# A change to a kernel

A Trainium2 kernel in Tile for eight cores. Each change is traced through the code before it is run; then its result is given, and at the end why.

## The inputs

From the reference program:

~~~python
D_MODEL = 1024
BATCH = 1
SEQ = 1024
DEPTH = 2
GRID_W = 64
CTX_LEN = 256
N_MIXERS = 4
ATT_HEADS = 8
ATT_DK = 64
ATT_DV = 2 * ATT_DK
ATT_QK_WIDTH = ATT_HEADS * 2 * ATT_DK
ATT_WIDTH = ATT_HEADS * ATT_DV
Q_BLOCK = 128
ROPE_BASE = 10000.0
CONF_WIDTH = D_MODEL
CONF_KW = 31
SC_WIDTH = D_MODEL
SC_KW = 3
POOL_WIDTH = D_MODEL
POOL_WINDOWS = (2, 4, 8, 16)
POOL_GROUP = POOL_WIDTH // len(POOL_WINDOWS)
DEEPNORM_ALPHA = (2 * DEPTH) ** 0.25
DEEPNORM_BETA = (8 * DEPTH) ** -0.25
LN_EPS = 1e-5
kernel_name = "hybrid_interleaved_diffusion_block"
_drawn_inputs = setup_float32
def setup_float32(seed: int = 0) -> dict:
    key = jax.random.key(0)
    ks = iter(jax.random.split(key, 64))
    nrm = lambda shape, s: jax.random.normal(next(ks), shape, jnp.float32) * s
    nA, nB, nC, nD = (_layers_of_kind(k) for k in range(N_MIXERS))
    D = D_MODEL
    return {
        "x": nrm((BATCH, SEQ, D), 1.0),
        "c": nrm((BATCH, D), 1.0),
        "ctx": nrm((BATCH, CTX_LEN, D), 1.0),
        "c_ctx": nrm((D,), 1.0),
        "mod_w": nrm((DEPTH, D, 3 * D), D ** -0.5),
        "mod_b": nrm((DEPTH, 3 * D), 0.02),
        "ln_g": 1.0 + nrm((DEPTH, D), 0.05),
        "ln_b": nrm((DEPTH, D), 0.02),
        "attn_w_in": nrm((nA, D, 2 * ATT_QK_WIDTH + 2 * ATT_WIDTH), D ** -0.5),
        "attn_w_out": nrm((nA, ATT_WIDTH, D), ATT_WIDTH ** -0.5 * DEEPNORM_BETA),
        "attn_lambda_q1": nrm((nA, ATT_DK), 0.1),
        "attn_lambda_k1": nrm((nA, ATT_DK), 0.1),
        "attn_lambda_q2": nrm((nA, ATT_DK), 0.1),
        "attn_lambda_k2": nrm((nA, ATT_DK), 0.1),
        "attn_subln_g": 1.0 + nrm((nA, ATT_DV), 0.05),
        "conf_w_in": nrm((nB, D, 3 * CONF_WIDTH), D ** -0.5),
        "conf_dw_w": nrm((nB, CONF_KW, CONF_WIDTH), CONF_KW ** -0.5),
        "conf_dw_b": nrm((nB, CONF_WIDTH), 0.02),
        "conf_ln_g": 1.0 + nrm((nB, CONF_WIDTH), 0.05),
        "conf_ln_b": nrm((nB, CONF_WIDTH), 0.02),
        "conf_w_out": nrm((nB, CONF_WIDTH, D), CONF_WIDTH ** -0.5 * DEEPNORM_BETA),
        "sc_w_in": nrm((nC, D, 4 * SC_WIDTH), D ** -0.5),
        "sc_conv_w": nrm((nC, SC_KW, SC_WIDTH), SC_KW ** -0.5),
        "sc_w_out": nrm((nC, SC_WIDTH, D), SC_WIDTH ** -0.5 * DEEPNORM_BETA),
        "pool_w_in": nrm((nD, D, 2 * POOL_WIDTH), D ** -0.5),
        "pool_w_group": nrm((nD, len(POOL_WINDOWS), POOL_GROUP, POOL_GROUP), POOL_GROUP ** -0.5),
        "pool_scale": 1.0 + nrm((nD, POOL_WIDTH), 0.1),
        "pool_w_out": nrm((nD, POOL_WIDTH, D), POOL_WIDTH ** -0.5 * DEEPNORM_BETA),
    }
def setup_float32(seed=0):
    import zlib
    import numpy as np
    out = dict(_drawn_inputs(seed))
    spreads = {}
    factors = {'mod_b': 5.643,
     'attn_lambda_q1': 200.0,
     'attn_lambda_q2': 45.952,
     'attn_lambda_k2': 23.464,
     'attn_subln_g': 8.0,
     'conf_dw_b': 8.0,
     'conf_ln_g': 8.0,
     'conf_ln_b': 29.984}
    for name, (base, spread) in spreads.items():
        noise = np.random.default_rng([zlib.crc32(name.encode()), seed]).standard_normal(out[name].shape)
        drawn = base * np.exp(spread * noise) if base else spread * noise
        out[name] = __import__('jax').numpy.asarray(drawn.astype(out[name].dtype))
    for name, factor in factors.items():
        out[name] = (out[name] * factor).astype(out[name].dtype)
    return out
def setup_inputs():
    return {k: jnp.asarray(v).astype(jnp.bfloat16) for k, v in setup_float32(0).items()}
~~~

## The kernel

This version passes the check below.

~~~python
import math
import numpy as np
import ml_dtypes
import concourse.bass as bass
from concourse import mybir
from concourse.libnrt import logical_to_physical_core_id, get_dma_mask_from_physical
BF = mybir.dt.bfloat16
F32 = mybir.dt.float32
AF = mybir.ActivationFunctionType
OP = mybir.AluOpType
AX = mybir.AxisListType
G = [list(range(8))]
W8 = ("core_a", "core_b", "hbm")
ALPHA = math.sqrt(2.0)
EPS = 1e-5
def input_shard_spec():
    return {
        "x": (None, W8, None),
        "ctx": (None, W8, None),
        "mod_w": (None, None, W8),
        "mod_b": (None, W8),
        "conf_dw_w": (None, None, W8),
        "conf_dw_b": (None, W8),
    }
def _consts():
    bf = ml_dtypes.bfloat16
    t = np.arange(1024)
    inv = 1.0 / (10000.0 ** (np.arange(0, 32, 2, dtype=np.float32) / 32))
    ar = (t // 64)[:, None] * inv[None]
    ac = (t % 64)[:, None] * inv[None]
    ang = np.concatenate([ar, ar, ac, ac], -1).astype(np.float32)
    cos = np.concatenate([np.cos(ang).T] * 2, 0)
    sin = np.concatenate([np.sin(ang).T] * 2, 0)
    rm = np.zeros((128, 128), np.float32)
    for b in range(0, 128, 32):
        for i in range(16):
            rm[b + 16 + i, b + i] = -1.0
            rm[b + i, b + 16 + i] = 1.0
    e4 = np.zeros((128, 32), np.float32)
    for p in range(128):
        e4[p, p % 32] = 1.0
    msk = np.zeros((128, 4), np.float32)
    sel = np.zeros((128, 8), np.float32)
    for p in range(31):
        msk[p, p % 4] = 0.5
        sel[p, p // 4] = 1.0
    cb = np.concatenate([np.eye(128), rm, e4, msk, sel, np.ones((128, 128))], 1).astype(bf)
    cf = np.concatenate([np.eye(128), np.ones((128, 128))], 1).astype(np.float32)
    return cb, cf, cos.astype(bf), sin.astype(bf)
def kernel(tc, ins, outs):
    nc = tc.nc
    out = outs[0]
    pid = nc.partition_id()
    cbn, cfn, cosn, sinn = _consts()
    d_cb = nc.inline_tensor(cbn, "k_cb")
    d_cf = nc.inline_tensor(cfn, "k_cf")
    d_cos = nc.inline_tensor(cosn, "k_cos")
    d_sin = nc.inline_tensor(sinn, "k_sin")
    with tc.sbuf_pool(name="sb", bufs=1) as sb, tc.sbuf_pool(name="wk", bufs=2) as wk, \
            tc.psum_pool(name="ps", bufs=1) as pp, \
            tc.manual_schedule(engines={mybir.EngineType.PE, mybir.EngineType.DVE, mybir.EngineType.Activation}):
        def S(shape, dt, name, tag=None):
            return sb.tile(shape, dt, name=name, tag=tag or name)
        def big():
            return pp.tile([128, 1024], F32, name="big", tag="big", bufs=2)
        def av(name):
            return pp.tile([128, 512], F32, name=name, tag="av", bufs=3)
        def misc(shape, dt):
            return pp.tile(shape, dt, name="misc", tag="misc", bufs=1)
        ld = nc.sync.dma_start
        xo = S([128, 1024], BF, "xo")
        co = S([32, 1024], BF, "co")
        crow = S([16, 128], BF, "crow")
        cb = S([128, 428], BF, "cb")
        cf = S([128, 256], F32, "cf")
        warm = S([128, 512], BF, "warm")
        nc.vector.memset(warm[:], 0.0)
        mw0 = S([128, 8, 384], BF, "mw0", "mw")
        mb = S([1, 2, 384], BF, "mb")
        nc.scalar.dma_start(out=crow[0:8, :], in_=ins["c"].rearrange("o (k p) -> (o k) p", p=128))
        nc.scalar.dma_start(out=crow[8:16, :], in_=ins["c_ctx"].rearrange("(k p) -> k p", p=128))
        ld(out=xo[:], in_=ins["x"][0])
        ld(out=cb[:], in_=d_cb[:])
        ld(out=co[:], in_=ins["ctx"][0])
        ld(out=mw0[:], in_=ins["mod_w"][0].rearrange("(k p) n -> p k n", p=128))
        ld(out=mb[:], in_=ins["mod_b"].rearrange("(o l) n -> o l n", o=1))
        wact = S([1, 1], F32, "wact")
        nc.scalar.activation(wact[:], warm[0:1, 0:1], AF.Tanh)
        def fill(n):
            fp_ = pp.tile([128, 512], F32, name="fill", tag="misc", bufs=1)
            for _ in range(n):
                nc.tensor.matmul(fp_[:], lhsT=warm[:, 0:128], rhs=warm[:], start=True, stop=True)
        fill(5)
        wi = ins["attn_w_in"][0].rearrange("(k p) n -> p k n", p=128)
        wvz = S([128, 8, 256], BF, "wvz")
        wa = [S([128, 8, 128], BF, f"wa{j}") for j in range(2)]
        ld(out=wa[0][:], in_=wi[:, :, bass.ds(pid * 128, 128)])
        ident = cb[:, 0:128]
        rm = cb[:, 128:256]
        e4 = cb[:, 256:288]
        msk = cb[0:32, 288:292]
        sel = cb[0:32, 292:300]
        onesb = cb[:, 300:428]
        identf = cf[:, 0:128]
        onesf = cf[:, 128:256]
        mm = nc.tensor.matmul
        negh = S([128, 1], F32, "negh")
        nc.gpsimd.memset(negh[:], -0.5)
        def tr(o, i, idn):
            mm(o, lhsT=i, rhs=idn, start=True, stop=True, is_transpose=True)
        xT = S([128, 8, 160], BF, "xT")
        def xtr(j):
            tps = pp.tile([128, 2, 160], BF, name="tps", tag="av", bufs=3)
            for i in range(2):
                k = 2 * j + i
                tr(tps[:, i, 0:128], xo[:, 128 * k:128 * k + 128], ident)
                tr(tps[:, i, 128:160], co[:, 128 * k:128 * k + 128], cb[0:32, 0:32])
            nc.vector.tensor_copy(xT[:, 2 * j:2 * j + 2, :], tps[:])
        xtr(0)
        cth = S([16, 128], F32, "cth")
        nc.scalar.activation(cth[:], crow[:], AF.Tanh, scale=0.5)
        csl = S([16, 128], BF, "csl")
        nc.vector.scalar_tensor_tensor(csl[:], cth[:], 1.0, crow[:], op0=OP.add, op1=OP.mult)
        ctp = misc([128, 16], BF)
        tr(ctp[:], csl[:], cb[0:16, 0:16])
        cT = S([128, 2, 8], BF, "cT")
        nc.vector.tensor_scalar_mul(cT[:].rearrange("p a b -> p (a b)"), ctp[:], 0.5)
        xal = S([128, 4, 8, 2, 160], BF, "xal", "xal")
        xall = [xal[:, j] for j in range(4)]
        colev = []
        def modcol(l, mw):
            mps = misc([128, 3, 2], F32)
            for i in range(3):
                cs = slice(128 * i, 128 * i + 128)
                for k in range(8):
                    mm(mps[:, i, :], lhsT=mw[:, k, cs], rhs=cT[:, :, k], start=(i == 0 and k == 0), stop=False, skip_group_check=True)
                mm(mps[:, i, :], lhsT=mb[0:1, l, cs], rhs=onesb[0:1, 0:2], start=False, stop=True, skip_group_check=True)
            col = S([128, 6], F32, f"mcol{l}")
            colev.append(nc.vector.tensor_copy(col[:].rearrange("p (a b) -> p a b", a=3), mps[:]))
            return col
        for j in range(1, 4):
            xtr(j)
        col0 = modcol(0, mw0)
        fill(7)
        mcr = [S([128, 24, 2], F32, f"modc{l}") for l in range(2)]
        with tc.collective(replica_groups=G, shared_outs=[xal[:], mcr[0][:]], sems=5) as cc:
            def agx(j):
                return cc.remote_dma_broadcast_einops(xall[j], xT[:, 2 * j:2 * j + 2, :], remote_sem=cc.sems[j],
                                                      repeat="R p k f -> S p R k f")
            n0 = agx(0)
            nr = cc.remote_dma_broadcast_einops(mcr[0][:].rearrange("p (r i) w -> p r (i w)", i=3), col0[:], remote_sem=cc.sems[4], repeat="R p f -> S p R f")
            fence0 = cc.wait_inc(cc.sems[0], n0, acquire=[xall[0]], block_collective=True)
            n1, n2, n3 = agx(1), agx(2), agx(3)
            cc.wait_inc(cc.sems[4], nr, acquire=[mcr[0][:]])
            cc.wait_inc(cc.sems[1], n1, acquire=[xall[1]])
            cc.wait_inc(cc.sems[2], n2, acquire=[xall[2]])
            fence1 = cc.wait_inc(cc.sems[3], n3, acquire=[xall[3]])
        def after(inst, fence):
            tc.add_manual_dep(inst.ins, fence.ins.name, mybir.DependencyInfo(mybir.DependencyClass.Sync, mybir.DependencyReason.DATA))
        def ldl(fence, **kw):
            after(nc.sync.dma_start(**kw), fence)
        ldl(colev[0], out=wa[1][:], in_=wi[:, :, bass.ds(pid * 128 + 1024, 128)])
        for j in (2, 3):
            ldl(fence1, out=wvz[:, :, 128 * (j - 2):128 * (j - 2) + 128], in_=wi[:, :, bass.ds(pid * 128 + j * 1024, 128)])
        mw1 = S([128, 8, 384], BF, "mw1", "mw")
        ldl(fence1, out=mw1[:], in_=ins["mod_w"][1].rearrange("(k p) n -> p k n", p=128))
        cos = S([128, 1024], BF, "cos")
        sin = S([128, 1024], BF, "sin")
        ldl(fence1, out=cos[:], in_=d_cos[:])
        ldl(fence1, out=sin[:], in_=d_sin[:])
        ldl(fence1, out=cf[:], in_=d_cf[:])
        def modcols(l):
            sc = mcr[l]
            nc.vector.tensor_scalar_add(sc[:, 8:16, :], sc[:, 8:16, :], 1.0)
            return sc
        def gate_fold(l, w, mc):
            gc = S([128, 8], F32, f"gatec{l}")
            nc.vector.tensor_scalar_mul(gc[:], mc[:, 16:24, 0], (0.25 if l else 1.0) / ALPHA)
            gd = S([128, 8, 128], BF, f"gated{l}", "gated")
            for k in range(8):
                nc.vector.tensor_scalar_mul(gd[:, k, :], ident, gc[:, k:k + 1])
            gr = S([128, 1024], BF, f"gater{l}", "gater")
            for h in range(2):
                ps = misc([128, 512], F32)
                mm(ps[:], lhsT=onesb, rhs=gd[:, 4 * h:4 * h + 4, :].rearrange("p a b -> p (a b)"), start=True, stop=True)
                nc.vector.tensor_copy(gr[:, 512 * h:512 * h + 512], ps[:])
            if w is None:
                return gr
            for k in range(8):
                nc.vector.tensor_mul(w[:, k, :], w[:, k, :], gr[:])
        mc0 = modcols(0)
        hx = [S([128, 1024], BF, f"hx{k}") for k in range(8)]
        hc = [S([128, 256], BF, f"hc{k}") for k in range(8)]
        for k in range(8):
            xa = xall[k // 2]
            nc.vector.tensor_scalar(hx[k][:].rearrange("p (r f) -> p r f", r=8), xa[:, :, k % 2, 0:128],
                                    mc0[:, 8 + k, 0:1], mc0[:, k, 0:1], op0=OP.mult, op1=OP.add)
            nc.scalar.activation(hc[k][:].rearrange("p (r f) -> p r f", r=8), xa[:, :, k % 2, 128:160], AF.Identity,
                                 scale=mc0[:, 8 + k, 1:2], bias=mc0[:, k, 1:2])
        qps, kps, kcps = big(), big(), av("kcps")
        for kk in (range(0, 2), range(2, 4), range(4, 6), range(6, 8)):
            for ps, w in ((qps, wa[0]), (kps, wa[1])):
                for k in kk:
                    for h in range(2):
                        mm(ps[:, 512 * h:512 * h + 512], lhsT=w[:, k, :], rhs=hx[k][:, 512 * h:512 * h + 512],
                           start=(k == 0), stop=(k == 7))
            for k in kk:
                mm(kcps[:, 0:256], lhsT=wa[1][:, k, :], rhs=hc[k][:], start=(k == 0), stop=(k == 7))
        qz = [[S([128, 512], BF, f"q{m}{h}") for h in range(2)] for m in range(2)]
        for h in range(2):
            nc.gpsimd.memset(qz[0][h][64:128, :], 0.0)
            nc.gpsimd.memset(qz[1][h][0:64, :], 0.0)
        lq = S([64, 4], BF, "lq")
        for j, n in enumerate(["attn_lambda_q1", "attn_lambda_k1", "attn_lambda_q2", "attn_lambda_k2"]):
            ldl(fence1, out=lq[:, j:j + 1], in_=ins[n].rearrange("o p -> p o"))
        sg = S([128, 128], BF, "sg")
        ldl(fence1, out=sg[:], in_=ins["attn_subln_g"][0].partition_broadcast(128))
        vrow = S([33, 128], BF, "vrow")
        ldl(fence1, out=vrow[0:8, :], in_=ins["conf_ln_g"].rearrange("o (k p) -> (o k) p", p=128))
        ldl(fence1, out=vrow[8:16, :], in_=ins["conf_ln_b"].rearrange("o (k p) -> (o k) p", p=128))
        ldl(fence1, out=vrow[16:24, :], in_=ins["ln_g"][0:1].rearrange("o (k p) -> (o k) p", p=128))
        ldl(fence1, out=vrow[24:32, :], in_=ins["ln_b"][0:1].rearrange("o (k p) -> (o k) p", p=128))
        ldl(fence1, out=vrow[32:33, :], in_=ins["conf_dw_b"][:])
        wcr = S([32, 128], BF, "wcr")
        nc.vector.memset(wcr[:], 0.0)
        ldl(fence1, out=wcr[0:31, :], in_=ins["conf_dw_w"][0])
        wo = S([128, 8, 1024], BF, "wo")
        ldl(fence1, out=wo[:], in_=ins["attn_w_out"][0].rearrange("(k p) n -> p k n", p=128))
        rq_ps = {}
        kTs = [S([128, 512], BF, "kT0"), S([128, 512], BF, "kT1"), S([128, 256], BF, "kTc")]
        qbs = {}
        def evac(which, h):
            qb = wk.tile([128, 512], BF, name="qb", bufs=4)
            nc.scalar.copy(qb[:], (qps if which == "q" else kps)[:, 512 * h:512 * h + 512])
            qbs[which, h] = qb
        def rope(which, h, ps):
            sl = slice(512 * h, 512 * h + 512)
            qb = qbs[which, h]
            mm(ps[:], lhsT=rm, rhs=qb[:], start=True, stop=True)
            t1 = wk.tile([128, 512], BF, name="t1")
            t2 = wk.tile([128, 512], BF, name="t2")
            nc.vector.tensor_mul(t1[:], qb[:], cos[:, sl])
            nc.vector.tensor_mul(t2[:], ps[:], sin[:, sl])
            if which == "q":
                nc.vector.tensor_add(qz[0][h][0:64, :], t1[0:64, :], t2[0:64, :])
                nc.vector.tensor_add(qz[1][h][64:128, :], t1[64:128, :], t2[64:128, :])
            else:
                nc.vector.tensor_add(kTs[h][:], t1[:], t2[:])
        vts = [S([128, 2, 129], BF, f"vt{p}") for p in range(5)]
        for p in range(5):
            nc.gpsimd.memset(vts[p][:, :, 128:129], 1.0)
        gz = S([128, 8, 128], F32, "gz")
        sg4 = S([128, 128], F32, "sg4")
        def vz(p, ps):
            for i in range(2):
                t = 2 * p + i
                for k in range(8):
                    mm(ps[:, 256 * i:256 * i + 256], lhsT=hx[k][:, 128 * t:128 * t + 128], rhs=wvz[:, k, :],
                       start=(k == 0), stop=(k == 7))
            pv = ps[:].rearrange("p (a b) -> p a b", a=2)
            th = wk.tile([128, 2, 128], F32, name="th")
            nc.scalar.activation(th[:], pv[:, :, 128:256], AF.Tanh, scale=0.5)
            nc.vector.tensor_copy(vts[p][:, :, 0:128], pv[:, :, 0:128])
            nc.vector.scalar_tensor_tensor(gz[:, 2 * p:2 * p + 2, :], th[:], 1.0, pv[:, :, 128:256],
                                           op0=OP.add, op1=OP.mult)
            nc.gpsimd.tensor_tensor(out=gz[:, 2 * p:2 * p + 2, :], in0=gz[:, 2 * p:2 * p + 2, :],
                                    in1=sg4[:].unsqueeze(1).to_broadcast([128, 2, 128]), op=OP.mult)
        def vctx():
            ps = misc([128, 512], F32)
            for i in range(2):
                for k in range(8):
                    mm(ps[:, 128 * i:128 * i + 128], lhsT=hc[k][:, 128 * i:128 * i + 128], rhs=wvz[:, k, 0:128],
                       start=(k == 0), stop=(k == 7))
            nc.vector.tensor_copy(vts[4][:, :, 0:128], ps[:, 0:256].rearrange("p (a b) -> p a b", a=2))
        wc = []
        rowb = []
        W = {}
        def rsqrt_(dst, var, eps):
            n = dst.shape[1]
            ve = wk.tile([128, 4], F32, name="ve")
            nc.vector.tensor_scalar_add(ve[:, 0:n], var, eps)
            nc.gpsimd.tensor_tensor(out=dst, in0=ve[:, 0:n], in1=negh[:].to_broadcast([128, n]), op=OP.pow)
        def prep_mod1():
            col1 = modcol(1, mw1)
            with tc.collective(replica_groups=G, shared_outs=[mcr[1][:]], sems=1) as cc:
                n = cc.remote_dma_broadcast_einops(mcr[1][:].rearrange("p (r i) w -> p r (i w)", i=3), col1[:],
                                                   remote_sem=cc.sems[0], repeat="R p f -> S p R f")
                fence2 = cc.wait_inc(cc.sems[0], n, acquire=[mcr[1][:]])
            wci = ins["conf_w_in"][0].rearrange("(k p) n -> p k n", p=128)
            for k in range(8):
                w = S([128, 3072], BF, f"wc{k}")
                ldl(fence2, out=w[:], in_=wci[:, k, :])
                wc.append(w)
            for nm in ("ln_g", "ln_b"):
                t = S([128, 1024], BF, f"{nm}0")
                ldl(fence2, out=t[:], in_=ins[nm][0].partition_broadcast(128))
                rowb.append(t)
            W["fence2"] = fence2
        def load_wco():
            wco = S([128, 8, 1024], BF, "wco", "xal")
            ldl(W["fence2"], out=wco[:], in_=ins["conf_w_out"][0].rearrange("(k p) n -> p k n", p=128))
            W["wco"] = wco
        evac("q", 0)
        evac("k", 0)
        evac("q", 1)
        evac("k", 1)
        nc.scalar.copy(kTs[2][:], kcps[:, 0:256])
        nc.vector.tensor_scalar_mul(sg4[:], sg[:], 0.4)
        vz(0, av("vz"))
        rope("q", 0, av("rq"))
        rope("k", 0, av("rq"))
        vz(1, av("vz"))
        def prep_lambda():
            lpf = S([64, 2], F32, "lpf")
            nc.vector.tensor_mul(lpf[:, 0:1], lq[:, 0:1], lq[:, 1:2])
            nc.vector.tensor_mul(lpf[:, 1:2], lq[:, 2:3], lq[:, 3:4])
            lps = misc([128, 2], F32)
            mm(lps[:], lhsT=onesf[0:64, :], rhs=lpf[:], start=True, stop=True)
            le = S([128, 2], F32, "le")
            nc.scalar.activation(le[:], lps[:], AF.Exp)
            nlam = S([128, 1], F32, "nlam")
            nc.vector.scalar_tensor_tensor(nlam[:], le[:, 1:2], -0.2, le[:, 0:1], op0=OP.add, op1=OP.subtract)
            W["nlam"] = nlam
        def prep_vec():
            mc1 = modcols(1)
            vps = misc([128, 33], BF)
            tr(vps[:], vrow[:], cb[0:33, 0:33])
            vcol = S([128, 33], F32, "vcol")
            nc.vector.tensor_copy(vcol[:], vps[:])
            acol = S([128, 8], F32, "acol")
            bcol = S([128, 8], F32, "bcol")
            nc.vector.tensor_mul(acol[:], vcol[:, 16:24], mc1[:, 8:16, 0])
            nc.vector.tensor_mul(bcol[:], vcol[:, 24:32], mc1[:, 8:16, 0])
            nc.vector.tensor_add(bcol[:], bcol[:], mc1[:, 0:8, 0])
            W["mc1"], W["vcol"], W["acol"], W["bcol"] = mc1, vcol, acol, bcol
        def prep_conv():
            wrep = S([32, 4, 4, 32], BF, "wrep")
            nc.gpsimd.tensor_tensor(out=wrep[:], in0=wcr[:].rearrange("p (g c) -> p g c", g=4).unsqueeze(2).to_broadcast([32, 4, 4, 32]),
                                    in1=msk.unsqueeze(1).unsqueeze(3).to_broadcast([32, 4, 4, 32]), op=OP.mult)
            wps = misc([128, 32], F32)
            for g in range(4):
                mm(wps[:, 8 * g:8 * g + 8], lhsT=wrep[:, g].rearrange("p s c -> p (s c)"), rhs=sel, start=True, stop=True)
            wcol = S([128, 32], BF, "wcol")
            nc.vector.tensor_copy(wcol[:], wps[:])
            w4 = S([128, 32, 32], BF, "w4")
            nc.gpsimd.tensor_tensor(out=w4[:], in0=wcol[:].unsqueeze(2).to_broadcast([128, 32, 32]),
                                    in1=e4.unsqueeze(1).to_broadcast([128, 32, 32]), op=OP.mult)
            u4 = S([128, 4, 1056], BF, "u4", "mw")
            nc.gpsimd.memset(u4[:, :, 0:16], 0.0)
            nc.gpsimd.memset(u4[:, :, 1036:1056], 0.0)
            W["w4"], W["u4"] = w4, u4
        def gfold(l, key, ks):
            def f():
                w = wo if l == 0 else W["wco"]
                for k in ks:
                    nc.vector.tensor_mul(w[:, k, :], w[:, k, :], W[key][:])
            return f
        def post0():
            tp = misc([128, 4, 128], BF)
            for i in range(4):
                tr(tp[:, i, :], ys[i][:], ident)
            nc.vector.tensor_copy(yT[:, 0:4, :], tp[:])
        ys = [S([128, 128], BF, f"ys{i}") for i in range(4)]
        hooks = {(0, 0): lambda: rope("k", 1, misc([128, 512], F32)), (0, 1): lambda: vz(2, misc([128, 512], F32)),
                 (0, 2): prep_mod1, (0, 3): lambda: vz(3, misc([128, 512], F32)), (0, 4): lambda: (vctx(), load_wco()),
                 (0, 5): lambda: rope("q", 1, misc([128, 512], F32)), (0, 6): prep_lambda,
                 (0, 7): lambda: W.update(gr0=gate_fold(0, None, mc0)), (0, 8): prep_conv,
                 (1, 2): post0, (1, 3): gfold(0, "gr0", (0, 1)), (1, 4): gfold(0, "gr0", (2, 3)), (1, 5): gfold(0, "gr0", (4, 5)),
                 (1, 6): gfold(0, "gr0", (6, 7)), (1, 7): prep_vec, (1, 8): lambda: W.update(gr1=gate_fold(1, None, W["mc1"]))}
        yT = S([128, 8, 128], BF, "yT")
        for qh in range(2):
            qs = slice(512 * qh, 512 * qh + 512)
            accs = [av(f"acc{b}") for b in range(3)]
            def slot(i):
                return accs[i // 3][:, 129 * (i % 3):129 * (i % 3) + 129]
            pts = {}
            def score(kt):
                sp = big()
                ks = slice(128 * (kt % 4), 128 * (kt % 4) + 128)
                kt_ = kTs[kt // 4]
                mm(sp[:, 0:512], lhsT=kt_[:, ks], rhs=qz[0][qh][:], start=True, stop=True)
                mm(sp[:, 512:1024], lhsT=kt_[:, ks], rhs=qz[1][qh][:], start=True, stop=True)
                p = wk.tile([128, 1024], BF, name="pexp", bufs=4)
                nc.scalar.activation(p[:], sp[:], AF.Exp, scale=0.125)
                pts[kt] = p
            score(0)
            for kt in range(10):
                if kt < 9:
                    score(kt + 1)
                if (qh, kt) in hooks:
                    hooks[qh, kt]()
                p = pts[kt]
                for i in range(8):
                    mm(slot(i), lhsT=p[:, 512 * (i % 2) + 128 * (i // 2):512 * (i % 2) + 128 * (i // 2) + 128],
                       rhs=vts[kt // 2][:, kt % 2, :], start=(kt == 0 and i % 3 == 0), stop=(kt == 9), skip_group_check=True)
            if qh == 0:
                asb = S([128, 9, 129], F32, "asb")
                for b in range(3):
                    nb = 3 if b < 2 else 2
                    (nc.scalar.copy if b == 1 else nc.vector.tensor_copy)(
                        asb[:, 3 * b:3 * b + nb, :], accs[b][:, 0:129 * nb].rearrange("p (a c) -> p a c", c=129))
                def slot(i):
                    return asb[:, i, :]
            lr = S([128, 8], F32, f"lr{qh}")
            for b in range(3):
                nb = 3 if b < 2 else 2
                src = asb[:, 3 * b:3 * b + nb, :] if qh == 0 else accs[b][:, 0:129 * nb].rearrange("p (a c) -> p a c", c=129)
                nc.vector.reciprocal(lr[:, 3 * b:3 * b + nb], src[:, :, 128])
            lm = S([128, 4], F32, f"lm{qh}")
            nc.vector.tensor_scalar_mul(lm[:], lr[:].rearrange("p (a b) -> p a b", b=2)[:, :, 1], W["nlam"][:])
            o = S([128, 4, 128], F32, f"o{qh}")
            ss = S([128, 4], F32, f"ss{qh}")
            rs = S([128, 4], F32, f"rs{qh}")
            t0s = []
            for i in range(4):
                t0 = wk.tile([128, 128], F32, name="t0", bufs=4)
                if qh == 0:
                    nc.vector.tensor_scalar_mul(t0[:], slot(2 * i)[:, 0:128], lr[:, 2 * i:2 * i + 1])
                else:
                    nc.scalar.activation(t0[:], slot(2 * i)[:, 0:128], AF.Copy, scale=lr[:, 2 * i:2 * i + 1])
                t0s.append(t0)
            if qh == 1:
                fill(12)
            for pr in range(2):
                for i in (2 * pr, 2 * pr + 1):
                    nc.vector.scalar_tensor_tensor(o[:, i, :], slot(2 * i + 1)[:, 0:128], lm[:, i:i + 1], t0s[i][:],
                                                   op0=OP.mult, op1=OP.add)
                for i in (2 * pr, 2 * pr + 1):
                    jk = wk.tile([128, 128], F32, name="jk")
                    nc.vector.scalar_tensor_tensor(jk[:], o[:, i, :], 1.0 / 128, o[:, i, :], op0=OP.mult, op1=OP.mult,
                                                   accum_out=ss[:, i:i + 1])
                rsqrt_(rs[:, 2 * pr:2 * pr + 2], ss[:, 2 * pr:2 * pr + 2], EPS)
            if qh == 0:
                for i in range(4):
                    nc.vector.scalar_tensor_tensor(ys[i][:], o[:, i, :], rs[:, i:i + 1], gz[:, i, :], op0=OP.mult, op1=OP.mult)
            else:
                tp = misc([128, 4, 128], BF)
                for i in range(4):
                    y = wk.tile([128, 128], BF, name="y")
                    nc.vector.scalar_tensor_tensor(y[:], o[:, i, :], rs[:, i:i + 1], gz[:, 4 + i, :], op0=OP.mult, op1=OP.mult)
                    tr(tp[:, i, :], y[:], ident)
                nc.vector.tensor_copy(yT[:, 4:8, :], tp[:])
        yA = S([128, 8, 128], BF, "yA", "xT")
        with tc.collective(replica_groups=G, shared_outs=[yA[:]], sems=1) as cc:
            n = cc.remote_dma_broadcast_einops(yA[:], yT[:], remote_sem=cc.sems[0], rearrange="R p S f -> S p R f")
            fence3 = cc.wait_inc(cc.sems[0], n, acquire=[yA[:]])
        vcol, acol, bcol, w4, u4 = W["vcol"], W["acol"], W["bcol"], W["w4"], W["u4"]
        g0r, b0r = rowb
        g1r = S([128, 1024], BF, "ln_g1", "cos")
        b1r = S([128, 1024], BF, "ln_b1", "sin")
        ldl(fence3, out=g1r[:], in_=ins["ln_g"][1].partition_broadcast(128))
        ldl(fence3, out=b1r[:], in_=ins["ln_b"][1].partition_broadcast(128))
        wco = W["wco"]
        gfold(1, "gr1", range(6))()
        xps = [av("xp0"), av("xp1")]
        for h in range(2):
            mm(xps[h][:], lhsT=ident, rhs=xo[:, 512 * h:512 * h + 512], start=True, stop=False)
        fill(3)
        st0 = S([128, 2, 6], F32, "st0")
        for h in range(2):
            for k in range(8):
                mm(xps[h][:], lhsT=yA[:, k, :], rhs=wo[:, k, 512 * h:512 * h + 512], start=False, stop=(k == 7))
            nc.vector.bn_stats(st0[:, h, :], xps[h][:])
        fill(7)
        mv0 = S([128, 2], F32, "mv0")
        nc.vector.bn_aggr(mv0[:], st0[:])
        nmu0 = S([128, 1], F32, "nmu0")
        rst0 = S([128, 1], F32, "rst0")
        rsqrt_(rst0[:], mv0[:, 1:2], EPS / (ALPHA * ALPHA))
        nc.vector.tensor_scalar_mul(nmu0[:], mv0[:, 0:1], -1.0)
        xc = [S([128, 512], BF, f"xc{h}", f"wa{h}") for h in range(2)]
        nc.scalar.activation(xc[0][:], xps[0][:], AF.Identity, bias=nmu0[:])
        nc.vector.tensor_scalar(xc[1][:], xps[1][:], mv0[:, 0:1], None, op0=OP.subtract)
        dg0 = S([128, 128], BF, "dg0")
        nc.vector.tensor_scalar_mul(dg0[:], ident, rst0[:])
        h1 = [S([128, 128], BF, f"h1_{k}") for k in range(8)]
        tps2 = [big(), big()]
        for k in range(8):
            mm(tps2[k % 2][:, 128 * (k // 2):128 * (k // 2) + 128], lhsT=xc[k // 4][:, 128 * (k % 4):128 * (k % 4) + 128],
               rhs=dg0[:], start=(k < 2), stop=True, skip_group_check=True)
        for k in range(8):
            src = tps2[k % 2][:, 128 * (k // 2):128 * (k // 2) + 128]
            if k % 2:
                nc.scalar.activation(h1[k][:], src, AF.Identity, scale=acol[:, k:k + 1], bias=bcol[:, k:k + 1])
            else:
                nc.vector.tensor_scalar(h1[k][:], src, acol[:, k:k + 1], bcol[:, k:k + 1], op0=OP.mult, op1=OP.add)
        gfold(1, "gr1", (6, 7))()
        x1 = S([128, 1024], BF, "x1", "hx1")
        for h in range(2):
            nc.scalar.activation(x1[:, 512 * h:512 * h + 512], xc[h][:], AF.Copy, scale=rst0[:])
        nc.gpsimd.tensor_tensor(out=x1[:], in0=x1[:], in1=g0r[:], op=OP.mult)
        nc.gpsimd.tensor_tensor(out=x1[:], in0=x1[:], in1=b0r[:], op=OP.add)
        uT = S([128, 8, 128], BF, "uT", "hx2")
        for j in range(2):
            ga = av("ga")
            gg = av("gg")
            for dst, base in ((gg, 1024), (ga, 0)):
                for i in range(4):
                    c0 = base + 128 * (4 * j + i)
                    for k in range(8):
                        mm(dst[:, 128 * i:128 * i + 128], lhsT=wc[k][:, c0:c0 + 128], rhs=h1[k][:], start=(k == 0), stop=(k == 7))
            th = wk.tile([128, 512], F32, name="thg", tag="th")
            nc.scalar.activation(th[:], gg[:], AF.Tanh, scale=0.5)
            nc.vector.scalar_tensor_tensor(uT[:, 4 * j:4 * j + 4, :].rearrange("p a b -> p (a b)"), th[:], 1.0, ga[:],
                                           op0=OP.add, op1=OP.mult)
        with tc.collective(replica_groups=G, shared_outs=[u4[:]], sems=1) as cc:
            n = 0
            for s in range(4):
                dst = u4[32 * s:32 * s + 32, :, 15 - s:15 - s + 1024].rearrange("c g (R f) -> c g R f", R=8)
                n += cc.remote_dma_broadcast_einops(dst, uT[:], remote_sem=cc.sems[0],
                                                    rearrange="R (g c) S f -> S c g R f", sizes={"g": 4})
            cc.wait_inc(cc.sems[0], n, acquire=[u4[:]])
        zs = S([128, 8, 128], BF, "zs", "hx3")
        for j in range(2):
            gg = av("zz")
            for i in range(4):
                c0 = 2048 + 128 * (4 * j + i)
                for k in range(8):
                    mm(gg[:, 128 * i:128 * i + 128], lhsT=wc[k][:, c0:c0 + 128], rhs=h1[k][:], start=(k == 0), stop=(k == 7))
            th = wk.tile([128, 512], F32, name="thz", tag="th")
            nc.scalar.activation(th[:], gg[:], AF.Tanh, scale=0.5)
            nc.vector.scalar_tensor_tensor(zs[:, 4 * j:4 * j + 4, :].rearrange("p a b -> p (a b)"), th[:], 1.0, gg[:],
                                           op0=OP.add, op1=OP.mult)
        cv = S([128, 8, 128], BF, "cv", "hx4")
        for h in range(2):
            cps = av("conv")
            if h == 0:
                sq = S([128, 8, 128], BF, "sq", "hx6")
            for j in range(8):
                for g in range(4):
                    mm(cps[32 * g:32 * g + 32, :], lhsT=w4[:, 8 * g + j, :], rhs=u4[:, g, 512 * h + 4 * j:512 * h + 4 * j + 512],
                       start=(j == 0), stop=(j == 7), tile_position=(0, 32 * g), skip_group_check=True)
            hs = slice(4 * h, 4 * h + 4)
            nc.scalar.activation(cv[:, hs, :].rearrange("p a b -> p (a b)"), cps[:], AF.Identity, bias=vcol[:, 32:33])
            nc.vector.tensor_mul(sq[:, hs, :], cv[:, hs, :], cv[:, hs, :])
        fill(4)
        stp = misc([128, 8, 2], F32)
        for k in range(8):
            for a, src in enumerate((cv, sq)):
                mm(stp[:, k, a:a + 1], lhsT=src[:, k, :], rhs=onesb[:, 0:1], start=(k == 0 and a == 0), stop=True,
                   skip_group_check=True)
        stl = S([128, 8, 2], F32, "stl")
        nc.vector.tensor_copy(stl[:], stp[:])
        fill(5)
        ct = S([128, 8, 128], BF, "ct", "hx5")
        sta = S([128, 8, 2], F32, "sta")
        with tc.collective(replica_groups=G, shared_outs=[ct[:], sta[:]], sems=2) as cc:
            n = cc.remote_dma_broadcast_einops(ct[:], cv[:], remote_sem=cc.sems[0], rearrange="R p S f -> S p R f")
            n2 = cc.remote_dma_broadcast_einops(sta[:], stl[:], remote_sem=cc.sems[1], rearrange="R p S f -> S p R f")
            cc.wait_inc(cc.sems[1], n2, acquire=[sta[:]])
            cc.wait_inc(cc.sems[0], n, acquire=[ct[:]])
        me = S([128, 2], F32, "me")
        nc.vector.tensor_reduce(me[:], sta[:].rearrange("p r a -> p a r"), axis=AX.X, op=OP.add)
        nm2 = S([128, 1], F32, "nm2")
        nc.vector.scalar_tensor_tensor(nm2[:], me[:, 0:1], -1.0 / 1024 / 1024, me[:, 0:1], op0=OP.mult, op1=OP.mult)
        va = S([128, 1], F32, "va")
        nc.vector.scalar_tensor_tensor(va[:], me[:, 1:2], 1.0 / 1024, nm2[:], op0=OP.mult, op1=OP.add)
        rst = S([128, 2], F32, "rst")
        rsqrt_(rst[:, 0:1], va[:], EPS)
        nc.vector.scalar_tensor_tensor(rst[:, 1:2], me[:, 0:1], -1.0 / 1024, rst[:, 0:1], op0=OP.mult, op1=OP.mult)
        bps = misc([128, 256], F32)
        for a in range(2):
            mm(bps[:, 128 * a:128 * a + 128], lhsT=rst[:, a:a + 1].to_broadcast([128, 128]), rhs=identf, start=(a == 0),
               stop=True, skip_group_check=True)
        bst = S([128, 2, 128], BF, "bst")
        nc.vector.tensor_copy(bst[:].rearrange("p a b -> p (a b)"), bps[:])
        y2 = S([128, 8, 128], BF, "y2", "hx7")
        n1 = S([128, 8, 128], BF, "n1", "wvz")
        thv = S([128, 8, 128], F32, "thv", "gz")
        fps = [av("fp0"), av("fp1")]
        for h in range(2):
            mm(fps[h][:], lhsT=ident, rhs=x1[:, 512 * h:512 * h + 512], start=True, stop=False)
        fill(6)
        for h in range(2):
            sl = slice(4 * h, 4 * h + 4)
            nc.vector.tensor_mul(n1[:, sl, :], ct[:, sl, :], bst[:, 0:1, :].to_broadcast([128, 4, 128]))
            nc.vector.tensor_add(n1[:, sl, :], n1[:, sl, :], bst[:, 1:2, :].to_broadcast([128, 4, 128]))
            for k in range(4 * h, 4 * h + 4):
                nc.vector.tensor_scalar(n1[:, k, :], n1[:, k, :], vcol[:, k:k + 1], vcol[:, 8 + k:9 + k], op0=OP.mult, op1=OP.add)
            nc.scalar.activation(thv[:, sl, :], n1[:, sl, :], AF.Tanh, scale=0.5)
            t3 = wk.tile([128, 4, 128], BF, name="t3")
            nc.vector.tensor_mul(t3[:], n1[:, sl, :], zs[:, sl, :])
            nc.vector.scalar_tensor_tensor(y2[:, sl, :], thv[:, sl, :], 1.0, t3[:], op0=OP.add, op1=OP.mult)
        for kk in (range(4), range(4, 8)):
            for h in range(2):
                sl = slice(512 * h, 512 * h + 512)
                for k in kk:
                    mm(fps[h][:], lhsT=y2[:, k, :], rhs=wco[:, k, sl], start=False, stop=(k == 7))
        st1 = S([128, 2, 6], F32, "st1")
        for h in range(2):
            nc.vector.bn_stats(st1[:, h, :], fps[h][:])
        mv1 = S([128, 2], F32, "mv1")
        nc.vector.bn_aggr(mv1[:], st1[:])
        rst1 = S([128, 1], F32, "rst1")
        rsqrt_(rst1[:], mv1[:, 1:2], EPS / (ALPHA * ALPHA))
        xf = S([128, 1024], BF, "xf", "asb")
        tf = S([128, 512], F32, "tf", "hx2")
        nc.vector.scalar_tensor_tensor(tf[:], fps[0][:], mv1[:, 0:1], g1r[:, 0:512], op0=OP.subtract, op1=OP.mult)
        nmr1 = S([128, 1], F32, "nmr1")
        nc.vector.scalar_tensor_tensor(nmr1[:], mv1[:, 0:1], -1.0, rst1[:], op0=OP.mult, op1=OP.mult)
        nc.vector.scalar_tensor_tensor(xf[:, 0:512], tf[:], rst1[:], b1r[:, 0:512], op0=OP.mult, op1=OP.add)
        xh = S([128, 512], BF, "xh", "hx3")
        nc.scalar.activation(xh[:], fps[1][:], AF.Identity, scale=rst1[:], bias=nmr1[:])
        nc.vector.tensor_mul(xh[:], xh[:], g1r[:, 512:1024])
        nc.vector.tensor_add(xf[:, 512:1024], xh[:], b1r[:, 512:1024])
        NP = 4
        CW = 1024 // NP
        with tc.collective(replica_groups=G, shared_outs=[wo[:]], sems=NP) as cc:
            for arm in tc.SwitchCoreId([mybir.EngineType.Pool], n=128):
                me_ = arm.logical % 8
                base = arm.logical - me_
                ph = logical_to_physical_core_id(base)
                msk_ = get_dma_mask_from_physical(int(arm), ph)
                if me_ == 0:
                    cc.wait_entry_barrier(synchronizes=[wo[:]])
                    tot = sum(bin(get_dma_mask_from_physical(logical_to_physical_core_id(base + r), ph)).count("1")
                              for r in range(1, 8))
                    for i in range(NP):
                        cc.wait_inc(cc.sems[i], tot, acquire=[wo[:, :, CW * i:CW * i + CW]])
                else:
                    for i in range(NP):
                        cs = slice(CW * i, CW * i + CW)
                        cc.remote_dma(wo[:, me_, cs], xf[:, cs], remote_sem=cc.sems[i], pid=ph % 8,
                                      routing_id=arm.pa.rid, dma_engine_mask=msk_)
        nc.scalar.dma_start(out=out[0, 0:128, :], in_=xf[:])
        for i in range(NP):
            cs = slice(CW * i, CW * i + CW)
            nc.sync.dma_start(out=out[0, 128:1024, cs].rearrange("(r p) f -> p r f", p=128), in_=wo[:, 1:8, cs])
~~~

## The check

Each version is built for the chip and then run in the instruction-level simulator with its race detector on. The run must end, and the outputs must be finite and agree with the reference within bounds. A version can fail by a data race, a semaphore race, a deadlock, NaN or inf, wrong values, a read of memory that it has not written, or a refusal by the build. The simulator fills memory that was never written with NaN and refuses most reads of bytes that still belong to an earlier tile. Tile gives a tile its slot at its first write; tiles of one tag take their slots in the order in which the code first writes them, while other ready work may be reordered; a deadlock over slots is found when the kernel is built.

## Change 1, to the kernel above

~~~diff
--- before.py
+++ after.py
@@ -65,7 +65,10 @@
             return pp.tile([128, 1024], F32, name="big", tag="big", bufs=2)
         def av(name):
             return pp.tile([128, 512], F32, name=name, tag="av", bufs=3)
+        pre = [True]
         def misc(shape, dt):
+            if pre[0]:
+                return pp.tile(shape, dt, name="avm", tag="av", bufs=3)
             return pp.tile(shape, dt, name="misc", tag="misc", bufs=1)
         ld = nc.sync.dma_start
         xo = S([128, 1024], BF, "xo")
@@ -134,14 +137,15 @@
                 cs = slice(128 * i, 128 * i + 128)
                 for k in range(8):
                     mm(mps[:, i, :], lhsT=mw[:, k, cs], rhs=cT[:, :, k], start=(i == 0 and k == 0), stop=False, skip_group_check=True)
-                mm(mps[:, i, :], lhsT=mb[0:1, l, cs], rhs=onesb[0:1, 0:2], start=False, stop=True, skip_group_check=True)
+                lastmm = mm(mps[:, i, :], lhsT=mb[0:1, l, cs], rhs=onesb[0:1, 0:2], start=False, stop=True, skip_group_check=True)
             col = S([128, 6], F32, f"mcol{l}")
-            colev.append(nc.vector.tensor_copy(col[:].rearrange("p (a b) -> p a b", a=3), mps[:]))
+            colev.append(lastmm)
+            nc.vector.tensor_copy(col[:].rearrange("p (a b) -> p a b", a=3), mps[:])
             return col
         for j in range(1, 4):
             xtr(j)
         col0 = modcol(0, mw0)
-        fill(7)
+        fill(4)
         mcr = [S([128, 24, 2], F32, f"modc{l}") for l in range(2)]
         with tc.collective(replica_groups=G, shared_outs=[xal[:], mcr[0][:]], sems=5) as cc:
             def agx(j):
@@ -149,9 +153,9 @@
                                                       repeat="R p k f -> S p R k f")
             n0 = agx(0)
             nr = cc.remote_dma_broadcast_einops(mcr[0][:].rearrange("p (r i) w -> p r (i w)", i=3), col0[:], remote_sem=cc.sems[4], repeat="R p f -> S p R f")
-            fence0 = cc.wait_inc(cc.sems[0], n0, acquire=[xall[0]], block_collective=True)
+            cc.wait_inc(cc.sems[4], nr, acquire=[mcr[0][:]], block_collective=True)
             n1, n2, n3 = agx(1), agx(2), agx(3)
-            cc.wait_inc(cc.sems[4], nr, acquire=[mcr[0][:]])
+            fence0 = cc.wait_inc(cc.sems[0], n0, acquire=[xall[0]])
             cc.wait_inc(cc.sems[1], n1, acquire=[xall[1]])
             cc.wait_inc(cc.sems[2], n2, acquire=[xall[2]])
             fence1 = cc.wait_inc(cc.sems[3], n3, acquire=[xall[3]])
@@ -286,6 +290,9 @@
                 n = cc.remote_dma_broadcast_einops(mcr[1][:].rearrange("p (r i) w -> p r (i w)", i=3), col1[:],
                                                    remote_sem=cc.sems[0], repeat="R p f -> S p R f")
                 fence2 = cc.wait_inc(cc.sems[0], n, acquire=[mcr[1][:]])
+            wco = S([128, 8, 1024], BF, "wco", "xal")
+            ldl(fence2, out=wco[:], in_=ins["conf_w_out"][0].rearrange("(k p) n -> p k n", p=128))
+            W["wco"] = wco
             wci = ins["conf_w_in"][0].rearrange("(k p) n -> p k n", p=128)
             for k in range(8):
                 w = S([128, 3072], BF, f"wc{k}")
@@ -296,20 +303,12 @@
                 ldl(fence2, out=t[:], in_=ins[nm][0].partition_broadcast(128))
                 rowb.append(t)
             W["fence2"] = fence2
-        def load_wco():
-            wco = S([128, 8, 1024], BF, "wco", "xal")
-            ldl(W["fence2"], out=wco[:], in_=ins["conf_w_out"][0].rearrange("(k p) n -> p k n", p=128))
-            W["wco"] = wco
         evac("q", 0)
         evac("k", 0)
         evac("q", 1)
         evac("k", 1)
         nc.scalar.copy(kTs[2][:], kcps[:, 0:256])
         nc.vector.tensor_scalar_mul(sg4[:], sg[:], 0.4)
-        vz(0, av("vz"))
-        rope("q", 0, av("rq"))
-        rope("k", 0, av("rq"))
-        vz(1, av("vz"))
         def prep_lambda():
             lpf = S([64, 2], F32, "lpf")
             nc.vector.tensor_mul(lpf[:, 0:1], lq[:, 0:1], lq[:, 1:2])
@@ -361,12 +360,33 @@
                 tr(tp[:, i, :], ys[i][:], ident)
             nc.vector.tensor_copy(yT[:, 0:4, :], tp[:])
         ys = [S([128, 128], BF, f"ys{i}") for i in range(4)]
-        hooks = {(0, 0): lambda: rope("k", 1, misc([128, 512], F32)), (0, 1): lambda: vz(2, misc([128, 512], F32)),
-                 (0, 2): prep_mod1, (0, 3): lambda: vz(3, misc([128, 512], F32)), (0, 4): lambda: (vctx(), load_wco()),
-                 (0, 5): lambda: rope("q", 1, misc([128, 512], F32)), (0, 6): prep_lambda,
-                 (0, 7): lambda: W.update(gr0=gate_fold(0, None, mc0)), (0, 8): prep_conv,
-                 (1, 2): post0, (1, 3): gfold(0, "gr0", (0, 1)), (1, 4): gfold(0, "gr0", (2, 3)), (1, 5): gfold(0, "gr0", (4, 5)),
-                 (1, 6): gfold(0, "gr0", (6, 7)), (1, 7): prep_vec, (1, 8): lambda: W.update(gr1=gate_fold(1, None, W["mc1"]))}
+        vz(0, av("vz"))
+        rope("q", 0, av("rq"))
+        rope("k", 0, av("rq"))
+        vz(1, av("vz"))
+        prep_mod1()
+        rope("k", 1, av("rq"))
+        vz(2, av("vz"))
+        rope("q", 1, av("rq"))
+        prep_lambda()
+        prep_conv()
+        vz(3, av("vz"))
+        W["gr0"] = gate_fold(0, None, mc0)
+        vctx()
+        pre[0] = False
+        hooks = {(0, 7): prep_vec, (0, 8): lambda: W.update(gr1=gate_fold(1, None, W["mc1"])),
+                 (1, 3): post0}
+        for i in range(8):
+            hooks[1, i + 1 if i < 2 else i + 2] = gfold(0, "gr0", (i,))
+        for i in range(4):
+            hooks[0, 3 + i] = gfold(0, "gr0", (i,))
+        hooks[1, 1] = gfold(0, "gr0", (4, 5))
+        hooks[1, 4] = gfold(0, "gr0", (6, 7))
+        for i in range(4):
+            hooks[1, 5 + i] = gfold(1, "gr1", (i,))
+        hooks.pop((1, 2), None)
+        hooks.pop((1, 9), None)
+        hooks[0, 7] = prep_vec
         yT = S([128, 8, 128], BF, "yT")
         for qh in range(2):
             qs = slice(512 * qh, 512 * qh + 512)
@@ -451,7 +471,7 @@
         ldl(fence3, out=g1r[:], in_=ins["ln_g"][1].partition_broadcast(128))
         ldl(fence3, out=b1r[:], in_=ins["ln_b"][1].partition_broadcast(128))
         wco = W["wco"]
-        gfold(1, "gr1", range(6))()
+        gfold(1, "gr1", (4, 5, 6, 7))()
         xps = [av("xp0"), av("xp1")]
         for h in range(2):
             mm(xps[h][:], lhsT=ident, rhs=xo[:, 512 * h:512 * h + 512], start=True, stop=False)
@@ -484,7 +504,6 @@
                 nc.scalar.activation(h1[k][:], src, AF.Identity, scale=acol[:, k:k + 1], bias=bcol[:, k:k + 1])
             else:
                 nc.vector.tensor_scalar(h1[k][:], src, acol[:, k:k + 1], bcol[:, k:k + 1], op0=OP.mult, op1=OP.add)
-        gfold(1, "gr1", (6, 7))()
         x1 = S([128, 1024], BF, "x1", "hx1")
         for h in range(2):
             nc.scalar.activation(x1[:, 512 * h:512 * h + 512], xc[h][:], AF.Copy, scale=rst0[:])
~~~

### Trace

1. The hunks in order.
 - `misc` returns a tile of PSUM tag "av" (3 banks) while `pre[0]` is True; afterwards it returns tag "misc" (1 bank).
 - `modcol` appends the last bias matmul to `colev` in place of the DVE copy. `fill(7)` becomes `fill(4)`.
 - In the first collective, `block_collective=True` moves from the wait on `sems[0]` to the wait on `sems[4]`.
 - The `wco` load (SBUF tag "xal") moves into `prep_mod1`, and `load_wco` is removed.
 - `vz`, `rope`, `prep_mod1`, `prep_lambda`, `prep_conv`, `gate_fold(0, ...)` and `vctx` leave the hooks for a straight run before the attention loop. The hook table is rebuilt.
 - `gfold(1, "gr1", ...)` is split between hooks (1,5) to (1,8) and the point after the loop.

2. PSUM sizes and slots. "big" takes 2 × 2 banks, "av" takes 3 and "misc" takes 1, so 8 banks in all, as before. The tiles that `misc` now puts in "av" are `ctp`, `mps`, `lps`, `wps`, the [128,512] F32 tiles of `gate_fold`, and the one of `vctx`. The largest is 512 × 4 = 2048 bytes, one bank. `fill` still names tag "misc" directly and has no reader, so its slot frees after its matmuls.

3. Can the "av" rotation stall on program order before the loop? First writes run `tps0`, `ctp`, `tps1`, `tps2`, `tps3`, `mps`, `kcps`, `vz`, `rq`, and so on. `tps1` takes the third slot, `tps2` needs the release of `tps0`, and `tps3` needs that of `ctp`. Their readers, `tensor_copy(xT...)` and the `cT` scaling, stand earlier on DVE than anything needing the later tiles. `mps` follows `tps1` and `kcps` follows `tps2`. `kcps` is read by `nc.scalar.copy(kTs[2][:], kcps[:, 0:256])` before `vz(0)`. Every later tile is consumed inside its own function. At the loop, the three `acc` tiles need the last three slots: `gate_fold`'s two tiles and the `vctx` tile, whose readers precede them on DVE. No cycle here.

4. `colev[0]` as a fence. `after` uses `fence.ins.name`, and `fill` and `tr` show only that `mm` is an ordinary engine call. Whether its return carries `.ins` like a DVE call's is not printed; nothing on the page speaks against it. The dependency only delays the load of `wa[1]`, a tile with its own tag, so moving it earlier endangers no data.

5. The collective. Each core sends `agx(0)` on `sems[0]` and `nr` on `sems[4]`, then blocks on `sems[4]`, then sends `n1`, `n2`, `n3`. Every core's `nr` send precedes its blocking wait, so no core waits for a send that stands behind its own wait. Each of the five semaphores has one send and one wait with its own count, and all five acquires remain: `mcr[0]`, then `xall[0]` to `xall[3]`. `fence0` has no other user. This place holds.

6. `wco` in "xal". Its first write is the load after `fence2`. The slot holds `xal`, whose last readers are the `hx` and `hc` computations, earlier on DVE and ACT than `prep_mod1`. `W["wco"]` is set before any hook runs. The old `load_wco` has no remaining caller.

7. "mw" and the `qb` buffers. "mw" is written in the order `mw0`, `mw1`, `u4`; `modcol(1, mw1)` finishes its reads in `prep_mod1`, ahead of `prep_conv`, whose memsets are the first writes of `u4`. `qb` has 4 buffers and exactly four `evac` calls. `rope("q", 1)` fills `qz[*][1]` and `rope("k", 1)` fills `kTs[1]` before the loop, so every score operand has a writer.

8. The hook table, built by hand. It starts with (0,7) `prep_vec`, (0,8) `gate_fold(1, ...)` and (1,3) `post0`. The loop over 8 puts `gfold(0, "gr0", (i,))` at (1,1), (1,2), (1,4), (1,5), (1,6), (1,7), (1,8), (1,9). The next loop puts i = 0, 1, 2, 3 at (0,3), (0,4), (0,5), (0,6). Then (1,1) becomes `gfold(0, "gr0", (4, 5))`, (1,4) becomes `gfold(0, "gr0", (6, 7))`, and (1,5) to (1,8) become `gfold(1, "gr1", (0..3))`. (1,2) and (1,9) are popped. Folds of `wo`: 0, 1, 2, 3, 4, 5, 6, 7, each once. Folds of `wco`: 0 to 3 in the loop, 4 to 7 after it, each once. The arithmetic is complete.

9. Names in that order. `prep_vec` at (0,7) sets `W["mc1"]`, which (0,8) reads. `mcr[1]` was acquired in `prep_mod1`. `W["gr1"]` is set at (0,8) before (1,5). `W["nlam"]` is set before the loop ends its first trip. No missing key.

10. Do the two gate rows live at the same time? `gate_fold` has `gr = S([128, 1024], BF, f"gater{l}", "gater")`. `S` passes the tag to pool `sb`, opened with `bufs=1`, so `gater0` and `gater1` share one slot. In the kernel before the change, the last use of `gr0` was hook (1,6) and `gate_fold(1, ...)` ran at (1,8). Now `gate_fold(1, ...)` runs at (0,8), while `gfold(0, "gr0", (4, 5))` runs at (1,1) and `gfold(0, "gr0", (6, 7))` at (1,4).

11. Following that slot. `gater0` is first written before the loop by `nc.vector.tensor_copy(gr[:, 512 * h:512 * h + 512], ps[:])` with l = 0. At (0,8) the same line with l = 1 is the first write of `gater1`, and needs the slot free. The slot frees only after every access to `gater0`, including `nc.vector.tensor_mul(w[:, k, :], w[:, k, :], W[key][:])` for k = 4, 5 at (1,1) and k = 6, 7 at (1,4). Those multiplies are on DVE. So is the waiting copy, and `manual_schedule` lists DVE, so its order is the code's order.

12. Could anything break the cycle? `W["gr0"]` is a single tile object, never copied elsewhere; the lambda at (0,8) sets `gr1` and leaves `gr0` alone. Reordering of ready work does not reach DVE here. The copy waits for multiplies queued behind it on its own engine, on every schedule. The neighbouring tag "gated" is safe: `gated0` is last read by `gate_fold(0)`'s own matmuls.

13. The rest. `post0` at (1,3) reads `ys`, written at the end of the first trip, and writes `yT[:, 0:4]` before the collective. `prep_vec` and `gate_fold(1)` use the single "misc" bank, with each reader on DVE directly after its matmul, apart from the cycle already found.

14. Weighing. The PSUM moves, the collective's new order and the `wco` move close. The one certain fault is the "gater" slot: `gater1` is written at (0,8) while `gater0` still has readers at (1,1) and (1,4) on the same in-order engine. Since slots are assigned when the kernel is built, the forecast is a deadlock found by the build, before any value or race could be judged.

Verdict before the run: it deadlocks (chance of passing: 3 in 100).

### Result

The version deadlocked.

~~~text
concourse.bass_interp.DeadlockException: Deadlock detected!
Tile gater1_743 (needed by I-746, InstTensorCopy from kernel.py::190) is waiting for a slot of tag 'gater' of pool 'sb' (bufs=1); all of that tag's slots are held by gater0_575.
Tile misc_747 (needed by I-748, InstMatmult from kernel.py::189) is waiting for a slot of tag 'misc' (without tag= or offset=, a tile's tag is its name) of pool 'ps' (bufs=1); all of that tag's slots are held by misc_744.
If the tiles on a line above must be live at the same time, raise bufs= for their tag or give some of them another tag.
Core 0, ins I-749, InstTensorCopy from kernel.py::190 deadlocked waiting for instruction I-748, InstMatmult from kernel.py::189 to complete in instruction I-749
Core 0, ins I-749, InstTensorCopy from kernel.py::190 deadlocked waiting for instruction I-746, InstTensorCopy from kernel.py::190 to start in instruction I-749
Core 0, ins I-750, InstMatmult from kernel.py::414 deadlocked waiting for instruction I-748, InstMatmult from kernel.py::189 to start in instruction I-750
Core 0, ins I-751, InstMatmult from kernel.py::414 deadlocked waiting for instruction I-750, InstMatmult from kernel.py::414 to start in instruction I-751
Core 0, ins I-752, InstMatmult from kernel.py::414 deadlocked waiting for instruction I-750, InstMatmult from kernel.py::414 to start in instruction I-752
Core 0, ins I-755, InstMatmult from kernel.py::414 deadlocked waiting for instruction I-754, InstMatmult from concourse/kernel
~~~

## Trying a fix

Steps 10 to 12 found it. gater1_743, first written by I-746 (line 190), waits for the slot held by gater0_575. misc_747, wanted by I-748 (line 189), waits only because the blocked I-746 is the reader of misc_744. The message is cut off.

~~~diff
--- before.py
+++ after.py
@@ -377,10 +377,8 @@
         hooks = {(0, 7): prep_vec, (0, 8): lambda: W.update(gr1=gate_fold(1, None, W["mc1"])),
                  (1, 3): post0}
-        for i in range(8):
-            hooks[1, i + 1 if i < 2 else i + 2] = gfold(0, "gr0", (i,))
         for i in range(4):
             hooks[0, 3 + i] = gfold(0, "gr0", (i,))
-        hooks[1, 1] = gfold(0, "gr0", (4, 5))
-        hooks[1, 4] = gfold(0, "gr0", (6, 7))
+        hooks[0, 1] = gfold(0, "gr0", (4, 5))
+        hooks[0, 2] = gfold(0, "gr0", (6, 7))
         for i in range(4):
             hooks[1, 5 + i] = gfold(1, "gr1", (i,))
~~~

All eight folds of `wo` now stand at (0,1) to (0,6), before the DVE copy at (0,8) that needs the slot of `gater0`. Dropping the loop over 8 keeps folds 0 and 2 from running again at (1,1) and (1,4). No memory is added. `wo` is only needed earlier on DVE, and its load waits on `fence1` alone. The remaining risk is a race or a stall elsewhere in the moved collective or loads, which the build's deadlock hid. Chance of passing: 85 in 100.

The patched version passed the check.

The pass confirms that, with every `gr0` fold ahead of (0,8), the slot cycle is gone and no second fault shows in the check; the patched version was not run on a chip. The patch cures the fault without more memory. It gives up the folds of `wo` at (1,1) and (1,4), which now load the first trip's DVE queue. Untried: a separate tag for `gater1`.

## Why change 1 failed

The deciding rule has three parts: the check states that a tile gets its slot at its first write, the message shows that the tiles of one tag share that tag's slots, and `manual_schedule` keeps DVE in the code's order. In the kernel before the change the last `gr0` fold stood at (1,6) and `gate_fold(1, ...)` at (1,8); that order protected the shared tag.

On a chip. The build stops while the instructions are being ordered, so no program exists and nothing reaches a chip.

The trace in hindsight. The forecast was right, and steps 10 to 12 decided it. Step 4 has one false phrase, "a tile with its own tag": `xc` is created with tag `f"wa{h}"`, so `xc[1]` later shares "wa1". `wa[1]` is written first in that tag, so the step's conclusion stands. Step 4 also left open whether an `mm` return serves as a fence; the patched version keeps `colev.append(lastmm)` and passes, which settles that. The same pass settles the PSUM moves, the collective's new order and the earlier `wco` load for the check. The counts in step 8 hold on recount: each of the eight `wo` and eight `wco` folds appears once.

To carry over. When hooks or prep calls are moved under a manual schedule, list for each tag the last reader of the tile whose slot is reused (with one buffer, the tile before) and the first write of the new one; if the write now precedes that reader on the same in-order engine, or the reader waits for the write through other engines, the build deadlocks.
